# A change to a kernel

A Trainium2 kernel in raw Bass. Each change is traced through the code before it is run; then its result is given, and at the end why.

## The inputs

From the reference program:

~~~python
D_MODEL = 1024
BATCH = 1
SEQ = 512
DEPTH = 2
DEC_BATCH = 8
DEC_SEQ = 16
PAST_LEN = 512
CHUNK = 64
N_AB = (DEPTH + 1) // 2
N_ATT = DEPTH // 2
D_A = D_MODEL // 2
HEAD_A = 64
H_A = D_A // HEAD_A
DECAY_LORA = 64
AAA_LORA = 64
GATE_LORA = 128
A_COLS = 3 * D_A + DECAY_LORA + AAA_LORA + GATE_LORA
LNX_EPS = 64e-5
D_B = D_MODEL - D_A
GROUP_CH = 16
N_GROUPS = D_B // GROUP_CH
P_STATE = 64
AB_COLS = A_COLS + D_B
HEAD_DIM = 64
N_HEADS = D_MODEL // HEAD_DIM
N_KV = 4
GQ = N_HEADS // N_KV
WINDOW = 128
WIN_CHUNKS = WINDOW // CHUNK
WIN_BUF = min(WINDOW, PAST_LEN)
QKV_COLS = (N_HEADS + 2 * N_KV) * HEAD_DIM
SCALE = HEAD_DIM ** -0.5
D_FF = 4 * D_MODEL
RMS_EPS = 1e-6
kernel_name = 'hybrid_rwkv7_s5_swa_stream_step'
~~~

The reference program's inputs, by name, type and shape:

~~~text
x_prompt: float32 [1, 512, 1024]
x_sample: float32 [8, 16, 1024]
state_rwkv: float32 [1, 8, 8, 64, 64]
state_shift: float32 [1, 8, 1792]
state_ssm_re: float32 [1, 8, 32, 64]
state_ssm_im: float32 [1, 8, 32, 64]
cache_k: float32 [1, 8, 128, 4, 64]
cache_v: float32 [1, 8, 128, 4, 64]
norm_mix: float32 [2, 1024]
norm_ffn: float32 [2, 1024]
ab_w_in: float32 [1, 1024, 2304]
ab_mu: float32 [1, 1792]
rwkv_w0: float32 [1, 512]
rwkv_w2: float32 [1, 64, 512]
rwkv_a0: float32 [1, 512]
rwkv_a2: float32 [1, 64, 512]
rwkv_g2: float32 [1, 128, 512]
rwkv_k_k: float32 [1, 512]
rwkv_k_a: float32 [1, 512]
rwkv_r_k: float32 [1, 8, 64]
rwkv_lnx_w: float32 [1, 512]
rwkv_lnx_b: float32 [1, 512]
s5_lam_re: float32 [1, 32, 64]
s5_lam_im: float32 [1, 32, 64]
s5_log_dt: float32 [1, 32]
s5_b_re: float32 [1, 32, 64, 16]
s5_b_im: float32 [1, 32, 64, 16]
s5_c_re: float32 [1, 32, 16, 64]
s5_c_im: float32 [1, 32, 16, 64]
s5_d: float32 [1, 512]
s5_w_glu: float32 [1, 512, 512]
ab_w_out: float32 [1, 1024, 1024]
att_w_qkv: float32 [1, 1024, 1536]
att_q_norm: float32 [1, 64]
att_k_norm: float32 [1, 64]
att_sinks: float32 [1, 16]
att_w_out: float32 [1, 1024, 1024]
ffn_w1: float32 [2, 1024, 4096]
ffn_w2: float32 [2, 4096, 1024]
~~~

## The kernel

This version passes the check below. Parts that the changes do not touch are left out, as marked.

~~~python
from contextlib import ExitStack
import concourse.bass as bass
from concourse import mybir
F32 = mybir.dt.float32
F32R = mybir.dt.float32r
ALU = mybir.AluOpType
ACT = mybir.ActivationFunctionType
AX = mybir.AxisListType
P = 128
D = 1024
KT = D // P
NP_TOK, NB, ST = 512, 8, 16
T = NP_TOK + NB * ST
HALF = T // 2
NPAIR = 4
A_TILES = 14
# ... lines 17 to 23 left out
SLOT = 2048
# ... lines 25 to 31 left out
N_IN, N_OUT, N_FF, N_QKV = 9, 4, 8, 6
SLOTS = N_IN + N_OUT + 4 * N_FF + N_QKV + N_OUT + 4 * N_FF
# ... lines 34 to 54 left out
def hybrid_step(nc, xT, w, prm, cst, shift, w2a2, g2, wglu, bc5, h05, s0, ckT, cv, cko, cvo,
                y, o_shift, o_srw, o_prw, o_s5p, o_s5s, o_kv, o_ck, o_cv):
    with ExitStack() as ctx:
# ... lines 58 to 61 left out
        WR = sb("WR", [P, 2, SLOT])
# ... lines 63 to 74 left out
        WH = sb("WH", [P, 2, SLOT], F32R)
        WL = sb("WL", [P, 2, SLOT], F32R)
# ... lines 77 to 82 left out
        with ExitStack() as c3:
# ... lines 84 to 120 left out
            WG = WR[:, 0].rearrange("p (k c) -> p k c", k=4)
# ... lines 122 to 124 left out
                return Z[:, 4 + p, 0:T]
            def KAPPA(p):
                return Z[:, 8 + p, 0:T]
        with ExitStack() as c7:
            sb("OUT_HI", [P, 6, T], F32, c7)
            EEA = sb("EEA", [P, 2, T], F32, c7)
            sb("OUT_LO", [P, 6, T], F32, c7)
            KSA = sb("KSA", [P, 2, NB, KEYS], F32, c7)
            Q = sb("Q", [P, 8, T], F32, c7)
            KR = sb("KR", [P, 2, T], F32, c7)
            VP = sb("VP", [P, 2, CH + T], F32, c7)
            KD = sb("KD", [P, 4, NP_TOK], F32, c7)
            sb("REST", [P, 2 * KT * T - 8 * T - 2 * T - 2 * (CH + T) - 4 * NP_TOK], F32, c7)
            KSB = sb("KSB", [P, 1, NB, KEYS], F32, c7)
            EEB = sb("EEB", [P, 2, T], F32, c7)
        XF = X[:, :, :].rearrange("p k t -> p (k t)")
        UC = XF[:, 0:2560].rearrange("p (a g c) -> p a g c", a=4, g=8)
        CLA = XF[:, 2560:3712].rearrange("p (i j t c) -> p i j t c", i=2, j=4, t=L5 + 1)
        TOE = XF[:, 3712:4736].rearrange("p (g c) -> p g c", g=8)
        GS5 = XF[:, 4736:4864]
        BBP = XF[:, 4864:5120].rearrange("p (i j c) -> p i j c", i=2, j=4)
        UD, YD = [nc.dram_tensor(n, (4, P, T), F32, kind="Internal").ap() for n in ("u_rows", "y_rows")]
        GD = nc.dram_tensor("g_rows", (4, P, P), F32, kind="Internal").ap()
        VS = XF[:, 1024:3072].rearrange("p (n c) -> p n c", n=NB)
        VW = XF[:, 3072:5120].rearrange("p (n c) -> p n c", n=NCH)
        PT = VP[:, :, :].rearrange("p i t -> p (i t)")[:, 0:1024].rearrange("p (g q) -> p g q", g=8)
        XD = nc.dram_tensor("x_spill", (P, KT, T), F32, kind="Internal").ap()
        sc_flat = SC[:, 2:4].rearrange("p a t -> p (a t)")
        RQ = sc_flat[:, 1024:1104].rearrange("p (k c) -> p k c", k=4)
        SM = sc_flat[:, 1104:1200].rearrange("p (u a g) -> p u a g", u=2, a=6)
        SPL = CS[:, C_PS * P:C_PS * P + 256]
        QS = sc_flat[:, 0:1024].rearrange("p (k b c) -> p k b c", k=4, b=NB)
        QSV = sc_flat[:, 0:1024].rearrange("p (k b a t) -> p k b a t", k=4, b=NB, a=2)
        def CL(j5):
            return CLB if j5 % 2 else CLA
        def KS(kv):
            return KSA[:, kv % 2] if kv < 3 else KSB[:, 0]
        def ee(i):
            return (EEA if i < N_EARLY else EEB)[:, i % 2]
        def o_tiles(i, x):
            kv, t = i // KV_UNITS, i % KV_UNITS
            return PS[:, 7, 0:256].rearrange("p (a q) -> p a q", a=2), x[:, 2 * kv:2 * kv + 2, t * P:(t + 1) * P]
        def LO(p):
            return Z[:, 4 + p, 0:T]
        def LC(p):
            return Z[:, 8 + p, 0:T]
        LS, ARS = O0, [AR2, AR1]
        def prm_col(name, i=0):
            return PR[:, PRM[name][0] + i:PRM[name][0] + i + 1]
        def prm_cols(name):
            return PR[:, PRM[name][0]:PRM[name][0] + PRM[name][1]]
        def cstt(i):
            return CS[:, i * P:(i + 1) * P]
        IDN, ONES, BD = cstt(C_ID), cstt(C_ONE), cstt(C_BD)
        I64 = CS[:, C_I64:C_I64 + 64]
        RST = CS[:, C_RST:C_RST + T]
        RSTD = CS[:, C_RST:C_RST + T]
        ROWM = CS[:, C_ROW:C_ROW + 4]
        MASK16 = CS[:, C_M16:C_M16 + 16]
        def half_mask(at):
            return CS[:, at:at + 64]
        def prompt_cols(ap2d):
            return ap2d[:, 0:NP_TOK].rearrange("p (c t) -> p t c", t=L5)
        def sample_cols(ap2d, h):
            return ap2d[:, NP_TOK:T].rearrange("p (b h t) -> p h t b", h=2, t=L5)[:, h]
        def sem(name):
            return ctx.enter_context(nc.semaphore(name))
# ... lines 192 to 198 stand in the diff
        sq_added = sem("sq_added")
        sq_ready, norm_sum, rms_ready = sem("sq_ready"), sem("norm_sum"), sem("rms_ready")
        xn_hi, xn_lo = sem("xn_hi"), sem("xn_lo")
        h_hi, h_lo = sem("h_hi"), sem("h_lo")
        dve_seq, act_seq = sem("dve_seq"), sem("act_seq")
        u_relayout = [sem(f"u_relayout{a}") for a in range(4)]
        ud_out = [sem(f"ud_out{a}") for a in range(4)]
        glu_w_in, s5_in = sem("glu_w_in"), sem("s5_in")
        yd_out, y_relayout = sem("yd_out"), [sem(f"y_relayout{a}") for a in range(4)]
        s5_arg, s5_fn = sem("s5_arg"), sem("s5_fn")
        m1t_ready, m1_transposed, m1_ready = sem("m1t_ready"), sem("m1_transposed"), sem("m1_ready")
        bb_ready, bbp_ready, cl_ready = sem("bb_ready"), sem("bbp_ready"), sem("cl_ready")
        g5_done, gs5_evac, gd_out, toe_in = sem("g5_done"), sem("gs5_evac"), sem("gd_out"), sem("toe_in")
        xs_done, xs_evac, hs_ready = sem("xs_done"), sem("xs_evac"), sem("hs_ready")
        y5_done, g_sq, g_arg, g_tanh, g_out = sem("y5_done"), sem("g_sq"), sem("g_arg"), sem("g_tanh"), sem("g_out")
        glu_done, glu_tanh, glu_out = sem("glu_done"), sem("glu_tanh"), sem("glu_out")
        z_edge, zl_ready, lora_w_in, s0_in = sem("z_edge"), sem("zl_ready"), sem("lora_w_in"), sem("s0_in")
        srw_stored, prw_stored = sem("srw_stored"), sem("prw_stored")
        ln_inv, ln_spread, ln_scaled = sem("ln_inv"), sem("ln_spread"), sem("ln_scaled")
        rwkv_zeros, bonus_in = sem("rwkv_zeros"), sem("bonus_in")
        mixed, lora_act, wa_done, wa_act = sem("mixed"), sem("lora_act"), sem("wa_done"), sem("wa_act")
        kk_sq, kk_sum, kk_norm = sem("kk_sq"), sem("kk_sum"), sem("kk_norm")
        kk_inv, kk_spread, b_ready, bk_ready = sem("kk_inv"), sem("kk_spread"), sem("b_ready"), sem("bk_ready")
        pool_seq, g2_in = sem("pool_seq"), sem("g2_in")
        cs_ready, decay_exp, feat_ready = sem("cs_ready"), sem("decay_exp"), sem("feat_ready")
        bonus_sum, bonus_ready = sem("bonus_sum"), sem("bonus_ready")
        tr_done, tok_ready, gram_done, gm_ready = sem("tr_done"), sem("tok_ready"), sem("gram_done"), sem("gm_ready")
        lv_done, u0_done, u0_ready = sem("lv_done"), sem("u0_done"), sem("u0_ready")
        lx_done, xm_ready, lt_done = sem("lx_done"), sem("xm_ready"), sem("lt_done")
        tt_first, tt_ready = sem("tt_first"), sem("tt_ready")
        au_done, au_ready, ro_done, rt_ready, o0_ready = (sem("au_done"), sem("au_ready"), sem("ro_done"),
                                                          sem("rt_ready"), sem("o0_ready"))
        um_ready, gh_done, gh_ready = sem("um_ready"), sem("gh_done"), sem("gh_ready")
        gs_done, gs_ready, se_done, se_ready = sem("gs_done"), sem("gs_ready"), sem("se_done"), sem("se_ready")
        st_done, st_ready = sem("st_done"), sem("st_ready")
        oo_done, o_ready, ln_sum, oc_ready, ln_sq, ln_sd, ab_out = (sem("oo_done"), sem("o_ready"), sem("ln_sum"),
                                                                   sem("oc_ready"), sem("ln_sq"), sem("ln_sd"),
                                                                   sem("ab_out"))
        qk_inv, qk_spread = sem("qk_inv"), sem("qk_spread")
        qk_sq, qk_sum, qk_rms, qk_ready = sem("qk_sq"), sem("qk_sum"), sem("qk_rms"), sem("qk_ready")
        v_pad, kd_ready, cache_in, vw_tr, vw_ready = (sem("v_pad"), sem("kd_ready"), sem("cache_in"), sem("vw_tr"),
                                                      sem("vw_ready"))
        qs_ready, ks_ready, ks_in = sem("qs_ready"), sem("ks_ready"), sem("ks_in")
        x_spilled = sem("x_spilled")
        sc_done, sm_sub, sm_exp, sm_p = sem("sc_done"), sem("sm_sub"), sem("sm_exp"), sem("sm_p")
        pt_tr, pt_ready, pv_done, o_hi, o_lo = sem("pt_tr"), sem("pt_ready"), sem("pv_done"), sem("o_hi"), sem("o_lo")
        stored = sem("stored")
        AO = N_IN + N_OUT + 4 * N_FF + N_QKV
        block = ctx.enter_context(nc.Block())
        def sequencer(eng, s):
            n = [0]
            def o(ins):
                n[0] += 1
                ins.then_inc(s, 1)
                eng.wait_ge(s, n[0])
            return o
        stages, at = {}, 0
        for name, n in (("in", N_IN), ("out", N_OUT), ("up00", N_FF), ("dn00", N_FF), ("up01", N_FF), ("dn01", N_FF),
                        ("qkv", N_QKV), ("ao", N_OUT), ("up10", N_FF), ("dn10", N_FF), ("up11", N_FF), ("dn11", N_FF)):
            stages[name] = (at, n)
            at += n
        assert at == SLOTS
        def unit0(name):
            return 2 * stages[name][0]
        def end_unit(name):
            return 2 * sum(stages[name])
        NORM_UNIT = {1: lambda k: unit0("out") + k + 1, 2: lambda k: unit0("dn01") + 2 * k + 2,
                     3: lambda k: unit0("ao") + k + 1}
        NORM_AT = {0: 0, 1: 2, 2: 3, 3: 4}
        GROUPS = [(0, 1), (2, 3), (4,)]
        BANK = [0, 2, 4]
        LEVELS = [5, 5, 3]
        LV_PAIR = sum(LEVELS)
        TOK_ORDER, TOK_BANK = [4, 0, 1, 2, 3], [4, 5, 4, 5, 4]
        NST = NCH - 1
        def place(t):
            return (t // 2, t % 2, 2) if t < 4 else (2, 0, 1)
        def gm_at(t, hh, a):
            g, i, n = place(t)
            return 1024 * g + 256 * (hh * n + i) + 64 * a
        def tt_at(t, a, hh):
            g, i, n = place(t)
            return 512 * g + 256 * i + 128 * a + 64 * hh
        def xm_at(t, hh):
            g, i, n = place(t)
            return 256 * g + 128 * i + 64 * hh
        def group_tokens(ap2d, g):
            t0, n = GROUPS[g][0], len(GROUPS[g])
            return ap2d[:, t0 * P:(t0 + n) * P].rearrange("p (i c k) -> p i c k", c=2, k=64)
        def group_banks(g, at):
            n = len(GROUPS[g])
            return PS[:, BANK[g]:BANK[g] + 2, at:at + 64 * n].rearrange("p c (i k) -> p i c k", k=64)
        def wa_bank(p, low):
            return 2 * low if p == 0 else 6
        def kk_bank(p):
            return 5 if p == 0 else 7
        def kk_back_bank(p):
            return 0 if p == 0 else 6
        def bonus_bank(p):
            return 2 if p == 0 else 6
        def ln_bank(p):
            return 4 if p == NPAIR - 1 else 6
        def active(l):
            return [g for g in range(3) if LEVELS[g] > l]
        def lvn(p, l, g):
            return p * LV_PAIR + sum(len(active(m)) for m in range(l)) + active(l).index(g)
        @block.sync
        def _(sp):
            for k in range(KT):
                if k == 1:
                    sp.dma_start(PR[:, :], prm).then_inc(params_in, 16)
                    sp.dma_start(WR[:, 0], w[0]).then_inc(w_in[0], 16)
                sp.dma_start(X[:, k], xT[:, k]).then_inc(x_in[k], 16)
            sp.dma_start(CS[:, 0:C_RST], cst[:, 0:C_RST]).then_inc(cst_in, 16)
            sp.dma_start(WR[:, 1], w[1]).then_inc(w_in[1], 16)
            def load(i):
                for r in range(2):
# ... lines 316 to 322 stand in the diff
                sp.dma_start(GD[j5], GS5).then_inc(gd_out, 16)
                sp.wait_ge(gd_out, 16 * (j5 + 1))
                if j5 > 0:
                    sp.wait_ge(y5_done, j5)
                rows = GD[j5].rearrange("(g c) x -> c g x", c=16)
                for n in range(L5):
                    sp.dma_start(TOE[16 * (7 - n):16 * (8 - n), :, 16 * n:P], rows[:, :, 0:P - 16 * n]).then_inc(toe_in, 16)
            load_in(2)
            load_in(3)
            load_in(4)
            load_in(5)
            toeplitz(0)
            load_in(6)
            load_in(7)
            toeplitz(1)
            toeplitz(2)
# ... lines 339 to 345 stand in the diff
                sp.dma_start(YD[a], UC[:, a].rearrange("p g c -> p (g c)")).then_inc(yd_out, 16)
                sp.wait_ge(yd_out, 16 * (a + 1))
            for a in range(4):
                rows = YD[a].rearrange("(t c) (g n) -> g c t n", c=16, g=8)
                for g in range(8):
                    sp.dma_start(UF[16 * g:16 * g + 16, a], rows[g]).then_inc(y_relayout[a], 16)
            for k in range(KT):
                sp.dma_start(X[:, k], xT[:, k]).then_inc(x_in[k], 16)
            sp.wait_ge(glu_done, 4)
            sp.dma_start(WR[:, 0], w[N_IN + 1]).then_inc(w_in[0], 16)
            sp.wait_ge(w_split, 2 * N_IN + 2)
            sp.dma_start(WR[:, 1], w[N_IN + 2]).then_inc(w_in[1], 16)
            with sp.Fori((N_IN + 3) // 2, SLOTS // 2) as i:
                load(i)
            if SLOTS % 2:
                sp.wait_ge(w_split, 2 * (SLOTS - 2))
                sp.dma_start(WR[:, 0], w[SLOTS - 1]).then_inc(w_in[0], 16)
        @block.gpsimd
# ... lines 364 to 376 stand in the diff
                zp = Z[:, tile, 1 + NP_TOK:ZW].rearrange("p (b t) -> p b t", b=NB)
                ds_ = dst[:, NP_TOK:T].rearrange("p (b t) -> p b t", b=NB)
                gt(dst[:, 0:NP_TOK], Z[:, tile, 0:NP_TOK], Z[:, tile, 1:1 + NP_TOK], S_)
                o(gt(ds_, zp[:, :, 0:ST], zp[:, :, 1:1 + ST], S_))
                o(gt(dst, dst, prm_col("mu", tile).broadcast_to((P, T)), M))
                gt(dst[:, 0:NP_TOK], dst[:, 0:NP_TOK], Z[:, tile, 1:1 + NP_TOK], A)
                return gt(ds_, ds_, zp[:, :, 1:1 + ST], A)
            def beta_kappa(p):
                pool.wait_ge(b_ready, p + 1)
                pool.wait_ge(decay_exp, p + 1)
                gt(BETA, TP[:, 3], TP[:, 1], M).then_inc(bk_ready, 1)
                gt(KAPPA(p), RKV[:, 1], TP[:, 1], M).then_inc(bk_ready, 1)
            def masked(a, src):
                four = (P, 4, 2, 64)
                return gt(TM3[:, a].rearrange("p b (h k) -> p b h k", h=2), src.unsqueeze(1).broadcast_to(four),
                          ROWM.unsqueeze(2).unsqueeze(3).broadcast_to(four), M).then_inc(um_ready, 1)
            def rwkv():
                pool.wait_ge(mixed, 2)
                mix(0, RKV[:, 0])
                mix(8, RKV[:, 2]).then_inc(mixed, 1)
                pool.wait_ge(y5_done, 4)
                pool.wait_ge(stored, 16 * 5)
                pool.wait_ge(mixed, 3)
                nc.gpsimd.memset(SG[:, 0], 0.0).then_inc(rwkv_zeros, 1)
                beta_kappa(0)
                for p in range(NPAIR):
                    pool.wait_ge(tr_done, 5 * p + 5)
                    if p + 1 < NPAIR:
                        pool.wait_ge(bonus_ready, p + 1)
                        mix(4 + p + 1, RKV[:, 1]).then_inc(mixed, 1)
                        mix(p + 1, RKV[:, 0])
                        mix(8 + p + 1, RKV[:, 2]).then_inc(mixed, 1)
                    pool.wait_ge(tok_ready, 5 * p + 1)
                    masked(0, TOK[:, 4, 0].rearrange("p (h k) -> p h k", h=2))
                    masked(2, TOK[:, 4, 2].rearrange("p (h k) -> p h k", h=2))
                    pool.wait_ge(au_ready, 3 * p + 1)
                    masked(1, AU[:, 4, :, 1])
                    if p + 1 < NPAIR:
                        beta_kappa(p + 1)
# ... lines 416 to 429 stand in the diff
            if SLOTS % 2:
                split(0, SLOTS // 2, True)
        @block.tensor
        def _(pe):
            mm, tr = nc.tensor.matmul, nc.tensor.transpose
            def norm(L):
                if L == 0:
                    pe.wait_ge(cst_in, 16)
                pe.wait_ge(sq_added, (KT - 1) * (L + 1))
                for h in range(2):
                    last = mm(PS[:, 4 + h, 0:HALF], ONES, SC[:, 3, h * HALF:(h + 1) * HALF], start=True, stop=True)
                last.then_inc(norm_sum, 1)
            def xn_wait(n):
                def wait(k):
                    pe.wait_ge(xn_hi, n * KT + k + 1)
                    pe.wait_ge(xn_lo, n * KT + k + 1)
                return wait
            def slot_as_ready(name, xh, xl, kt, wait, order, L=None):
                s0 = stages[name][0]
                pe.wait_ge(w_split, 2 * s0 + 2)
                wh = WH[:, s0 % 2].rearrange("p (k c) -> p k c", k=kt)
                wl = WL[:, s0 % 2].rearrange("p (k c) -> p k c", k=kt)
                if s0 > 0:
                    pe.wait_ge(unit_evac, 2 * s0)
                for n, k in enumerate(order):
                    wait(n)
                    for j in range(2):
                        for h in (range(2) if kt == KT else [j]):
                            out = PS[:, 2 * j + (h if kt == KT else 0), 0:HALF]
                            cols = slice(h * HALF, (h + 1) * HALF)
                            wc = slice(j * P, (j + 1) * P) if kt == KT else slice(0, P)
                            mm(out, wh[:, k, wc], xh[:, k, cols], start=(n == 0), stop=False)
                            mm(out, wh[:, k, wc], xl[:, k, cols], start=False, stop=False)
                            last = mm(out, wl[:, k, wc], xh[:, k, cols], start=False, stop=(n == kt - 1))
                        if n == kt - 1:
                            last.then_inc(unit_done, 1)
                    if L is not None and n == (KT - 1 if L == 0 else 2):
                        norm(L)
# ... lines 468 to 474 stand in the diff
                    bank = first[j] if first else 2 * j
                    if name == "in" and i == 2:
                        pe.wait_ge(unit_evac, j + 1)
                    elif bank < 4:
                        pe.wait_ge(unit_evac, 2 * i + (2 * s0 + j - 1))
                    if bank == 4:
                        pe.wait_ge(rms_ready, 1)
                    for h in (range(2) if kt == KT else [j]):
                        out = PS[:, bank + (h if kt == KT else 0), 0:HALF]
                        cols = slice(h * HALF, (h + 1) * HALF)
                        wc = slice(j * P, (j + 1) * P) if kt == KT else slice(0, P)
                        for k in range(kt):
                            mm(out, wh[:, k, wc], xh[:, k, cols], start=(k == 0), stop=False)
                            mm(out, wh[:, k, wc], xl[:, k, cols], start=False, stop=False)
                            last = mm(out, wl[:, k, wc], xh[:, k, cols], start=False, stop=(k == kt - 1))
                            if h == 1 and k == kt - 1 and between:
                                last.then_inc(unit_done, 1)
                            if between:
                                between(48 * j + 24 * h + 3 * k + 3)
                    if not between:
                        last.then_inc(unit_done, 1)
            def stage(name, xh, xl, kt, wait=None, order=None, L=None):
                if wait:
                    slot_as_ready(name, xh, xl, kt, wait, order or range(kt), L)
                    slot(name, 1, 1, xh, xl, kt)
                with pe.Fori(1 if wait else 0, stages[name][1] // 2) as i:
                    for u in range(2):
                        slot(name, 2 * i + u, u, xh, xl, kt)
            def s5_transposes(j5):
                pe.wait_ge(m1t_ready, j5 + 1)
                if j5 > 0:
                    pe.wait_ge(gs5_evac, j5)
                    pe.wait_ge(xs_evac, 2 * j5)
                for ri in range(2):
                    for j in range(4):
                        last = tr(PS[:, 4 + ri, j * P:(j + 1) * P], M1T[:, ri, j], IDN)
                    last.then_inc(m1_transposed, 1)
            def s5_ends(j5):
                pe.wait_ge(u_relayout[j5], 16 * L5)
                pe.wait_ge(m1_ready, 2 * j5 + 2)
                for ri in range(2):
                    for j in range(4):
                        for g in range(2):
                            q = slice(64 * g, 64 * g + 64)
                            last = mm(PS[q, 4 + ri, j * NC5:(j + 1) * NC5], M1[:, ri, j, q], UC[:, j5, 4 * g + j],
                                      start=True, stop=True)
                    last.then_inc(xs_done, 1)
            def s5_kernel(j5):
                pe.wait_ge(cl_ready, j5 + 1)
                pe.wait_ge(bbp_ready, j5 + 1)
                pe.wait_ge(xs_evac, 2 * j5 + 1)
                for j in range(4):
                    for ri in range(2):
                        last = mm(PS[32 * j:32 * j + 32, 4, 0:P], BBP[:, ri, j],
                                  CL(j5)[:, ri, j, 0:L5].rearrange("p t c -> p (t c)"), start=(ri == 0), stop=(ri == 1))
                last.then_inc(g5_done, 1)
            def s5_y(j5):
                pe.wait_ge(toe_in, 16 * L5 * (j5 + 1))
                pe.wait_ge(hs_ready, j5 + 1)
                if j5 > 0:
                    pe.wait_ge(g_out, j5)
                for j in range(4):
                    for g in range(2):
                        q, out = slice(64 * g, 64 * g + 64), PS[:, 6 + g, j * NC5:(j + 1) * NC5]
                        mm(out, TOE[:, 2 * j + g], UC[:, j5, 4 * g + j], start=True, stop=False)
                        for ri in range(2):
                            last = mm(out, CL(j5)[q, ri, j, 1:1 + L5].rearrange("p t c -> p (t c)"), HS[q, ri, j],
# ... lines 542 to 986 left out
            def ao_part(j, ks):
                s0 = stages["ao"][0]
                wh = WH[:, s0 % 2].rearrange("p (k c) -> p k c", k=KT)
                wl = WL[:, s0 % 2].rearrange("p (k c) -> p k c", k=KT)
                wc = slice(j * P, (j + 1) * P)
                for k in ks:
# ... lines 993 to 998 left out
                    if k == KT - 1:
                        last.then_inc(unit_done, 1)
            def qkv_attention():
# ... lines 1002 to 1007 left out
                pe.wait_ge(w_split, 2 * AO + 2)
# ... lines 1009 to 1034 left out
                with pe.Fori(1, N_OUT // 2) as i:
# ... lines 1036 to 1049 left out
            for i in range(2, N_IN):
# ... lines 1051 to 1061 left out
        def _(act):
# ... lines 1063 to 1148 left out
            def in_stage():
# ... lines 1150 to 1177 left out
                act.wait_ge(unit_evac, 2 * N_IN)
# ... lines 1179 to 1233 left out
            def tiles(p):
# ... lines 1235 to 1247 left out
                act.dma_start(S0[:, :, :], s0[p]).then_inc(s0_in, 16)
# ... lines 1249 to 1293 left out
            def hidden(name, hidx):
                u0, b = unit0(name), FF_TILES * hidx
                if hidx % 2 == 1:
                    act.wait_ge(unit_done, u0)
                act.wait_ge(unit_evac, u0)
                with act.Fori(0, FF_TILES // 2) as i:
# ... lines 1300 to 1352 left out
            def qkv_attention():
# ... lines 1354 to 1369 left out
                for q in range(UNITS + 1):
# ... lines 1371 to 1385 left out
                    if q == 15:
                        act.wait_ge(unit_done, end_unit("qkv"))
# ... lines 1388 to 1417 left out
        def _(dve):
# ... lines 1419 to 1421 left out
            M, A, S_ = ALU.mult, ALU.add, ALU.subtract
# ... lines 1423 to 1426 left out
            def norm_low(L, n, k):
# ... lines 1428 to 1431 left out
                stt(xl[:, k], X[:, k], prm_col("g", 8 * L + k), xh[:, k].bitcast(F32), M, S_).then_inc(xn_lo, 1)
# ... lines 1433 to 1436 left out
            def evac_in(u):
                dve.wait_ge(unit_done, u + 1)
# ... lines 1439 to 1463 left out
            def cmul(outs, a, b, tmp):
# ... lines 1465 to 1468 left out
                for r_out, i_out, pick in outs:
                    tt(r_out, pick(tmp[0]), pick(tmp[1]), S_)
# ... lines 1471 to 1509 left out
            def s5_inputs():
# ... lines 1511 to 1522 left out
                o(tt(s[14], s[14], s[15], S_))
# ... lines 1524 to 1546 left out
            def s5_powers(j5):
# ... lines 1548 to 1559 left out
                tt(m1t[0], t[0], t[1], S_)
                tt(m1t[1], t[2], t[3], A).then_inc(m1t_ready, 1)
                dve.wait_ge(m1t_ready, j5 + 1)
            def s5_outs(j5):
# ... lines 1564 to 1575 left out
                tt(CL(j5)[:, 0].rearrange("p j t c -> p (j t c)"), TM[:, 0, 0:n], TM[:, 1, 0:n], S_)
                stt(CL(j5)[:, 1].rearrange("p j t c -> p (j t c)"), TM[:, 2, 0:n], -1.0, TM[:, 3, 0:n], M, S_).then_inc(cl_ready, 1)
                dve.wait_ge(cl_ready, j5 + 1)
            def s5_kernel(j5):
                dve.wait_ge(g5_done, j5 + 1)
                if j5 > 0:
                    dve.wait_ge(gd_out, 16 * j5)
                stt(GS5[:, 0:16], MASK16, prm_col("d5", j5), PS[:, 4, 0:16], M, A)
                v.tensor_copy(GS5[:, 16:P], PS[:, 4, 16:P]).then_inc(gs5_evac, 1)
            def s5_samples(j5):
                pr = slice(4 * j5, 4 * j5 + 4)
                two = (P, 2, 4, NB)
                p8 = [PW[:, ri, pr, L5:L5 + 1].unsqueeze(1).broadcast_to(two) for ri in range(2)]
                a, b = [TM[:, 2 * i:2 * i + 2, 512:512 + 4 * NB].rearrange("p i (j b) -> p i j b", j=4) for i in range(2)]
                v.tensor_copy(HS[:, :, :, NCP:NCP + NB], HB[:, :, 0, pr])
                for h in range(2):
                    tt(a, HB[:, :, h, pr], p8[0], M)
                    o(tt(b, HB[:, :, h, pr], p8[1], M))
                    tt(a[:, 0], a[:, 0], b[:, 1], S_)
                    o(tt(a[:, 1], a[:, 1], b[:, 0], A))
                    xs = XS[:, :, :, NCP + h * NB:NCP + (h + 1) * NB]
                    if h == 0:
                        tt(HS[:, :, :, NCP + NB:NCP + 2 * NB], a, xs, A)
                    o(tt(HB[:, :, h + 1, pr], a, xs, A))
            def s5_states(j5):
                pr = slice(4 * j5, 4 * j5 + 4)
                both = (P, 2, 4, NCP)
                dve.wait_ge(xs_evac, 2 * j5 + 2)
                e = [ET[:, ri, pr].unsqueeze(1).broadcast_to(both) for ri in range(2)]
                a, b = [TM[:, 2 * i:2 * i + 2, 0:4 * NCP].rearrange("p i (j c) -> p i j c", j=4) for i in range(2)]
                x = XS[:, :, :, 0:NCP]
                tt(a, x, e[0], M)
                o(tt(b, x, e[1], M))
                tt(a[:, 0], a[:, 0], b[:, 1], A)
                o(tt(a[:, 1], a[:, 1], b[:, 0], S_))
                rho = RHO[:, :, :].rearrange("p j c -> p (j c)")
                for i in range(2):
                    last = v.tensor_tensor_scan(TM[:, 2 + i, 0:4 * NCP], rho, TM[:, i, 0:4 * NCP], 0.0, M, A)
                o(last)
                tt(a, b, e[0], M)
                o(tt(HS4, b, e[1], M))
                if j5 > 0:
                    dve.wait_ge(y5_done, j5)
                for ri, op in ((0, S_), (1, A)):
                    tt(HS[:, ri, :, 1:NCP], a[:, ri, :, 0:NCP - 1], HS4[:, 1 - ri, :, 0:NCP - 1], op)
                    tt(HE[:, ri, pr], a[:, ri, :, NCP - 1], HS4[:, 1 - ri, :, NCP - 1], op)
                s5_samples(j5)
                v.engine_nop().then_inc(hs_ready, 1)
            def mix(tile, dst):
                zp = Z[:, tile, 1 + NP_TOK:ZW].rearrange("p (b t) -> p b t", b=NB)
                ds_ = dst[:, NP_TOK:T].rearrange("p (b t) -> p b t", b=NB)
                tt(dst[:, 0:NP_TOK], Z[:, tile, 0:NP_TOK], Z[:, tile, 1:1 + NP_TOK], S_)
                o(tt(ds_, zp[:, :, 0:ST], zp[:, :, 1:1 + ST], S_))
                stt(dst[:, 0:NP_TOK], dst[:, 0:NP_TOK], prm_col("mu", tile), Z[:, tile, 1:1 + NP_TOK], M, A)
                return stt(ds_, ds_, prm_col("mu", tile), zp[:, :, 1:1 + ST], M, A)
            def mix_first():
                dve.wait_ge(unit_evac, 2 * N_IN)
                v.tensor_copy(ZL[:, :, 0:1], Z[:, :, NP_TOK:NP_TOK + 1])
                o(v.tensor_copy(ZL[:, :, 1:1 + NB], Z[:, :, 1 + NP_TOK:ZW].rearrange("p a (b t) -> p a b t", b=NB)[:, :, :, ST]))
                v.engine_nop().then_inc(zl_ready, 1)
                mix(12, TL[:, 0])
                mix(13, TL[:, 1]).then_inc(mixed, 1)
                mix(4, RKV[:, 1]).then_inc(mixed, 1)
            def gelu_arg(j5):
                dve.wait_ge(g_sq, j5 + 1)
                gq = GQ.rearrange("p i j c -> p i (j c)")
                stt(gq, gq, 1.0, PS[:, 6:8, 0:4 * NC5], A, M).then_inc(g_arg, 1)
            def gelu_out(j5):
# ... lines 1644 to 1649 stand in the diff
                v.memset(TOE[:, :, :], 0.0)
                o(v.memset(BBP[:, :, :, :], 0.0))
                next(tables)
                rstd(0)
                next(tables)
                next(tables)
                evac_in(0)
# ... lines 1657 to 1662 stand in the diff
                next(turns)
# ... lines 1664 to 1675 stand in the diff
                dve.wait_ge(ud_out[1], 16)
                o(v.memset(HS[:, :, :, 0:1], 0.0))
# ... lines 1678 to 1683 stand in the diff
                s5_powers(2)
                gelu_arg(0)
# ... lines 1686 to 1701 stand in the diff
                gelu_arg(2)
                s5_kernel(3)
                gelu_out(2)
                evac_in(15)
                s5_states(3)
                gelu_arg(3)
                evac_in(16)
                gelu_out(3)
                evac_in(17)
                mix_first()
            def glu(j):
                dve.wait_ge(glu_tanh, j + 1)
                stt(GO[j], GO[j], 1.0, UF[:, j].rearrange("p t c -> p (t c)"), A, M).then_inc(glu_out, 1)
            def decay_sums(p):
                T1, T2, T3 = [TP[:, a] for a in range(3)]
                dve.wait_ge(wa_act, 2 * p + 1)
                if p > 0:
                    dve.wait_ge(bk_ready, 2 * p)
                else:
                    dve.wait_ge(rst_in, 16)
                o(ts(T1, T3, 1.0, -0.5 * EXPM05, A, M))
                o(v.tensor_tensor_scan(T2, RST, T1, 0.0, M, A))
                tt(T1, T2, T1, S_).then_inc(cs_ready, 1)
            def rates(p):
                K, T4 = RKV[:, 1], TP[:, 3]
                dve.wait_ge(wa_act, 2 * p + 2)
                dve.wait_ge(mixed, 2 * p + 3)
                o(ts(T4, T4, 0.5, 0.5, M, A))
                ts(KAPPA(p), K, prm_col("k_k", p), None, M)
                o(ts(BETA, T4, -1.0, prm_col("k_a", p), A, M))
                o(stt(K, BETA, 1.0, K, A, M))
            def bonus_terms(p):
                stt(BO[p % 2], RKV[:, 0], prm_col("r_k", p), RKV[:, 1], M, M).then_inc(bonus_in, 1)
            def kk_inverse(p):
                dve.wait_ge(kk_norm, p + 1)
                o(ts(KN[:, 0:10], KN[:, 0:10], 1e-12, None, ALU.max))
                o(v.reciprocal(KN[:, 0:10], KN[:, 0:10]))
                v.tensor_copy(TP[:, 4].rearrange("p (a c) -> p a c", c=64),
                              KN[:, 0:10].unsqueeze(2).broadcast_to((P, 10, 64))).then_inc(kk_inv, 1)
            def kk_scale(p):
                T4, T5, bank = TP[:, 3], TP[:, 4], kk_back_bank(p)
                dve.wait_ge(kk_spread, p + 1)
                o(tt(T5, PS[:, bank:bank + 2, :].rearrange("p a c -> p (a c)")[:, 0:T], KAPPA(p), M))
                tt(T4, T5, T4, M).then_inc(b_ready, 1)
            def reads_in(p):
                T1, T3, T5 = TP[:, 0], TP[:, 2], TP[:, 4]
                if p == 0:
                    dve.wait_ge(rwkv_zeros, 1)
                dve.wait_ge(decay_exp, p + 1)
                five = lambda ap: ap.rearrange("p (a t) -> p a t", a=5)
                stt(ARS[p % 2][:, :, 0], five(T5), -1.0, five(T1), M, M)
                o(tt(ARS[p % 2][:, :, 1], five(RKV[:, 0]), five(T3), M))
                v.tensor_copy(PEND[:, p % 2, 0:NCH], T3[:, CH - 1:NP_TOK:CH])
                v.tensor_copy(PEND[:, p % 2, NCH:NCH + NB], T3[:, NP_TOK + ST - 1:T:ST]).then_inc(feat_ready, 1)
            def bonus(p):
                dve.wait_ge(bonus_sum, p + 1)
                tt(h2(BO[p % 2]), halves(bonus_bank(p)), h2(RKV[:, 2]), M).then_inc(bonus_ready, 1)
            def finish_1(p):
                dve.wait_ge(oo_done, p + 1)
                dve.wait_ge(o0_ready, p + 1)
                tt(h2(LO(p)), halves(6), h2(O0), A).then_inc(o_ready, 1)
            def finish_2(p):
                dve.wait_ge(ln_sum, 3 * p + 1)
                stt(h2(LC(p)), halves(ln_bank(p)), -1.0 / 64, h2(LO(p)), M, A).then_inc(oc_ready, 1)
            def finish_3(p):
                dve.wait_ge(ln_sd, p + 1)
                o(v.reciprocal(KN[:, 10:20], KN[:, 10:20]))
# ... lines 1769 to 1945 left out
            def ab_low(k):
                dve.wait_ge(xn_hi, KT + AB_ORDER.index(k) + 1)
                if k < 4:
                    tt(XLB[:, k], Z[:, k, 0:T], XHB[:, k].bitcast(F32), S_).then_inc(xn_lo, 1)
                else:
                    hi = XHB[:, k].bitcast(F32)
                    stt(prompt_cols(XLB[:, k]), GO5[k - 4][:, :, 0:NCP], 0.25, prompt_cols(hi), M, S_)
                    for h in range(2):
                        last = stt(sample_cols(XLB[:, k], h), GO5[k - 4][:, :, NCP + h * NB:NCP + (h + 1) * NB], 0.25,
                                   sample_cols(hi, h), M, S_)
                    last.then_inc(xn_lo, 1)
            def add_tiles(name, L):
                dve.wait_ge(unit_evac, unit0(name))
                for k in range(KT):
                    u = unit0(name) + k
                    dve.wait_ge(unit_done, u + 1)
# ... lines 1962 to 1968 left out
            def add_halves_norm(name, L):
                u0 = unit0(name)
                dve.wait_ge(unit_evac, u0)
                for k in range(KT):
                    for j in range(2):
                        dve.wait_ge(unit_done, u0 + 2 * k + j + 1)
# ... lines 1975 to 1977 left out
            def add_halves(name):
                u0 = unit0(name)
                dve.wait_ge(unit_evac, u0)
                with dve.Fori(0, KT) as i:
                    for j in range(2):
                        dve.wait_ge(unit_done, 2 * i + (u0 + j + 1))
                        xk = X[:, bass.ds(i, 1), j * HALF:(j + 1) * HALF].rearrange("p a t -> p (a t)")
                        tt(xk, PS[:, 2 * j, 0:HALF], xk, A).then_inc(unit_evac, 1)
            def hidden(name, hidx):
                u0, b = unit0(name), FF_TILES * hidx
                with dve.Fori(0, FF_TILES // 2) as i:
                    for j in range(2):
                        dve.wait_ge(unit_done, 2 * i + (u0 + j + 1))
# ... lines 1991 to 1993 left out
                        tt(HL[:, m].rearrange("p a t -> p (a t)"), SC[:, 2 + j],
                           HH[:, m].rearrange("p a t -> p (a t)").bitcast(F32), S_).then_inc(h_lo, 1)
# ... lines 1996 to 2010 left out
            def qkv_evac(j):
                u0, tile = unit0("qkv"), QKV_TILES[j]
                dve.wait_ge(unit_done, u0 + j + 1)
# ... lines 2014 to 2023 left out
            def new_keys(kv):
                if kv == 2:
                    dve.wait_ge(sc_done, KV_UNITS)
                if kv == 3:
                    dve.wait_ge(unit_done, end_unit("qkv"))
# ... lines 2029 to 2045 left out
            def less_max(i):
# ... lines 2047 to 2059 left out
                tt(sm[2], sm[1], sink, S_).then_inc(sm_sub, 1)
# ... lines 2061 to 2066 left out
            def out_low(i):
# ... lines 2068 to 2070 left out
                tt(dst, ps, hi.bitcast(F32), S_).then_inc(o_lo, 1)
            def qkv_attention():
                dve.wait_ge(unit_done, unit0("qkv"))
# ... lines 2074 to 2156 left out
def kernel(**inputs):
# ... lines 2158 to 2172 left out
    w_in = up(np.concatenate([w_ab[:, :A_TILES * P], w_ab[:, A_TILES * P + order]], axis=1))[[6, 7, 8, 0, 2, 4, 1, 3, 5]]
    slots = [w_in, up(x["ab_w_out"][0][np.concatenate([np.arange(512), 512 + order])])]
# ... lines 2175 to 2199 left out
    s0 = x["state_rwkv"][0].reshape(NB, NPAIR, 2, 64, 64).transpose(1, 2, 4, 0, 3)
# ... lines 2201 to 2204 left out
    arrays = dict(
# ... lines 2206 to 2208 left out
        s0=s0.reshape(NPAIR, P, NB, 64), ckT=ckT, cv=cv[:, 64:].reshape(NB, 64, 256).transpose(1, 0, 2),
# ... lines 2210 to 2232 left out
~~~

## The check

Each version is built for the chip and then run in the instruction-level simulator with its race detector on. The run must end, and the outputs must be finite and agree with the reference within bounds. A version can fail by a data race, a semaphore race, a deadlock, NaN or inf, wrong values, a read of memory that it has not written, or a refusal by the build. The simulator fills memory that was never written with NaN and refuses most reads of bytes that still belong to an earlier tile.

## Change 1, to the kernel above

~~~diff
--- before.py
+++ after.py
@@ -192,7 +192,7 @@
         params_in, cst_in, rst_in = sem("params_in"), sem("cst_in"), sem("rst_in")
         x_in = [sem(f"x_in{k}") for k in range(KT)]
         w_in = [sem("w_in0"), sem("w_in1")]
-        w_split = sem("w_split")
+        w_split, w_low = sem("w_split"), sem("w_low")
         wh_in = [sem("wh_in0"), sem("wh_in1")]
         unit_done = sem("unit_done")
         unit_evac = sem("unit_evac")
@@ -316,7 +316,7 @@
                     sp.wait_ge(w_split, 4 * i + (2 * r - 2))
                     sp.dma_start(WR[:, r], w[bass.ds(2 * i + r, 1)].rearrange("a p c -> p (a c)")).then_inc(w_in[r], 16)
             def load_in(n):
-                sp.wait_ge(w_split, 2 * n - 2)
+                sp.wait_ge(*((w_split, 2 * n - 2) if n < 4 else (w_low, n - 3)))
                 sp.dma_start(WR[:, n % 2], w[n]).then_inc(w_in[n % 2], 16)
             def toeplitz(j5):
                 sp.wait_ge(gs5_evac, j5 + 1)
@@ -339,7 +339,7 @@
             load_in(8)
             toeplitz(3)
             load_in(9)
-            sp.wait_ge(w_split, 2 * N_IN)
+            sp.wait_ge(w_low, N_IN - 2)
             sp.dma_start(WG, wglu).then_inc(glu_w_in, 16)
             for a in range(4):
                 sp.wait_ge(g_out, a + 1)
@@ -364,13 +364,13 @@
         def _(pool):
             def wslot(i):
                 return w[i] if isinstance(i, int) else w[bass.ds(i, 1)].rearrange("a p c -> p (a c)")
-            def split(r, k, reused):
+            def split(r, k, reused, n=2):
                 if reused:
                     pool.wait_ge(unit_done, 4 * k + (2 * r - 2))
                 pool.dma_start(WH[:, r], wslot(2 * k + r)).then_inc(wh_in[r], 16)
                 pool.wait_ge(w_in[r], 16 * k + 16)
                 pool.wait_ge(wh_in[r], 16 * k + 16)
-                nc.gpsimd.tensor_tensor(WL[:, r], WR[:, r], WH[:, r].bitcast(F32), ALU.subtract).then_inc(w_split, 2)
+                nc.gpsimd.tensor_tensor(WL[:, r], WR[:, r], WH[:, r].bitcast(F32), ALU.subtract).then_inc(w_split, n)
             o = sequencer(pool, pool_seq)
             gt, M, A, S_ = nc.gpsimd.tensor_tensor, ALU.mult, ALU.add, ALU.subtract
             def mix(tile, dst):
@@ -416,14 +416,14 @@
             split(0, 0, False)
             split(1, 0, False)
             pool.wait_ge(cst_in, 16)
-            with pool.Fori(1, N_IN // 2) as i:
-                for r in range(2):
-                    split(r, i, True)
-            split(0, N_IN // 2, True)
+            for n in range(2, N_IN):
+                pool.wait_ge(unit_done, 2 * n - 2)
+                pool.dma_start(WH[:, n % 2], w[n]).then_inc(wh_in[n % 2], 16)
             rwkv()
             pool.wait_ge(gh_done, 2 * NPAIR)
             pool.wait_ge(ro_done, NPAIR)
-            split(1, N_IN // 2, True)
+            pool.wait_ge(w_low, N_IN - 2)
+            split(1, N_IN // 2, True, 2 * N_IN - 2)
             with pool.Fori(N_IN // 2 + 1, SLOTS // 2) as i:
                 for r in range(2):
                     split(r, i, True)
@@ -468,7 +468,7 @@
             def slot(name, i, u, xh, xl, kt, first=None, between=None):
                 s0 = stages[name][0]
                 par = (s0 + u) % 2
-                pe.wait_ge(w_split, 2 * i + 2 * (s0 + 1))
+                pe.wait_ge(*((w_low, i - 1) if name == "in" and i > 1 else (w_split, 2 * i + 2 * (s0 + 1))))
                 wh = WH[:, par].rearrange("p (k c) -> p k c", k=kt)
                 wl = WL[:, par].rearrange("p (k c) -> p k c", k=kt)
                 for j in range(2):
@@ -1644,6 +1644,11 @@
                 dve.wait_ge(g_tanh, j5 + 1)
                 stt(UC[:, j5].rearrange("p (i j) c -> p i (j c)", i=2), GT.rearrange("p i j c -> p i (j c)"), 1.0,
                     PS[:, 6:8, 0:4 * NC5], A, M).then_inc(g_out, 1)
+            def low_part(n):
+                r, k = n % 2, n // 2
+                dve.wait_ge(w_in[r], 16 * k + 16)
+                dve.wait_ge(wh_in[r], 16 * k + 16)
+                tt(WL[:, r], WR[:, r], WH[:, r].bitcast(F32), S_).then_inc(w_low, 1)
             def in_stage(steps):
                 tables, inputs, turns = steps, s5_inputs(), s5_turns()
                 dve.wait_ge(xn_lo, KT)
@@ -1657,6 +1662,7 @@
                 next(turns)
                 next(tables)
                 evac_in(1)
+                low_part(2)
                 evac_in(2)
                 next(inputs)
                 next(inputs)
@@ -1664,12 +1670,14 @@
                 next(turns)
                 next(turns)
                 evac_in(3)
+                low_part(3)
                 evac_in(4)
                 s5_outs(0)
                 s5_powers(0)
                 evac_in(5)
                 next(turns)
                 next(turns)
+                low_part(4)
                 evac_in(6)
                 s5_powers(1)
                 next(turns)
@@ -1678,6 +1686,7 @@
                 o(v.memset(RHO[:, :, 0:1], 0.0))
                 evac_in(7)
                 s5_kernel(0)
+                low_part(5)
                 evac_in(8)
                 s5_states(0)
                 s5_outs(1)
@@ -1686,16 +1695,19 @@
                 evac_in(9)
                 gelu_out(0)
                 s5_kernel(1)
+                low_part(6)
                 evac_in(10)
                 s5_states(1)
                 evac_in(11)
                 s5_powers(3)
+                low_part(7)
                 evac_in(12)
                 s5_outs(2)
                 gelu_arg(1)
                 s5_kernel(2)
                 evac_in(13)
                 s5_states(2)
+                low_part(8)
                 evac_in(14)
                 gelu_out(1)
                 s5_outs(3)
~~~

### Trace

1. The hunks in order.
 - A semaphore `w_low` is added beside `w_split`.
 - `load_in(n)` waits `w_low >= n-3` for n >= 4. The `WG` load waits `w_low >= N_IN-2` = 7.
 - `split` gains an increment argument `n=2`.
 - Pool's loop over slots 2..8 becomes only `unit_done` waits plus `WH` DMAs. The split of slot 9 waits `w_low >= 7` and adds 2*9-2 = 16.
 - PE `slot` waits `w_low >= i-1` for "in" with i > 1.
 - DVE gains `low_part(n)`, which writes `WL[:, n%2]`, called for n = 2..8 inside `in_stage`.

2. Counts of `w_split`. `split(0,0)` and `split(1,0)` bring it to 2 and 4. `load_in(2)` waits 2, `load_in(3)` waits 4, and slot 1 waits 2*1+2*(0+1) = 4, all met. The next increment is at slot 9: 4+16 = 20. The "out" stage waits 2*9+2 = 20, and SP waits 2*N_IN+2 = 20 before loading slot 11. Later splits add 2 each, as the later waits expect. No printed wait asks for a value from 5 to 19 any more: the old `2 * N_IN` wait and the in-stage waits moved to `w_low`.

3. Counts of `w_low`. The calls run in the order 2,3,...,8 on one engine, so `low_part(n)` makes it n-1. PE slot 2 waits 1, slot 5 waits 4, slot 8 waits 7: each is exactly that slot's low part. `load_in(4)` waits 1, which is `low_part(2)`, the last reader of `WR[:,0]`. `load_in(8)` waits 5, which is `low_part(6)`. `load_in(9)` waits 6, which is `low_part(7)`. `WG`, which lies in `WR[:,0]`, waits 7, which is `low_part(8)`. Every reuse of `WR` sits behind its reader.

4. Can a `WH` DMA overwrite bytes still read? Slot n reuses the half of slot n-2, with units 2n-4 and 2n-3, so `unit_done >= 2n-2` covers PE: n=2 gives 2, n=5 gives 8, n=8 gives 14. The old formula 4k+2r-2 gives the same. The new reader is DVE's `low_part(n-2)`. PE's slot n-2 waited on `w_low` for that very part before its matmuls, so `unit_done` implies that read is over. For n=2 and 3 the earlier reader is Pool's own subtract, covered through `w_split`, the slot's matmuls and `unit_done`. This holds.

5. Who writes `WL` and when? `low_part(n)` writes the half that PE read in slot n-2. It waits `wh_in[r] >= 16k+16`, and that DMA was issued only after `unit_done >= 2n-2`. The calls also follow `evac_in(2n-3)`, whose own wait is `unit_done >= 2n-2`: `low_part(2)` after `evac_in(1)`, `low_part(5)` after `evac_in(7)`, `low_part(8)` after `evac_in(13)`. The writer before was Pool (slots 0 and 1), ordered by `w_split` through PE. Slot 9 returns to Pool: it waits `w_low >= 7`, then `unit_done >= 4*4+2-2` = 16, so slot 7's matmuls and `low_part(7)` are both over.

6. Semaphore race on the DMA counters? Pool no longer waits on `wh_in` between DMAs, so could DMAs of slots 2 and 4 be in flight together on `wh_in[0]`? The DMA skill page warns that such increments can mix. Slot 4's DMA waits `unit_done >= 6`, which needs slot 2, which needs `w_low >= 1`, which needs `wh_in[0] >= 32` already met. The same chain orders later pairs. For `w_in`, `load_in(4)` waits on `low_part(2)`, which waited `w_in[0] >= 32`. Values agree at the end: slot 9 needs 16*4+16 = 80, from slots 1,3,5,7,9, on both `w_in[1]` and `wh_in[1]`.

7. Deadlock between DVE and PE: DVE now blocks inside its ordered program. PE slot n, j=0, already waits `unit_evac >= 2n-1`, which is `evac_in(2n-2)`. Each `low_part(n)` stands before that call: 3 before 4, 4 before 6, 5 before 8, 6 before 10, 7 before 12, 8 before 14. So for n >= 3 with banks below 4, `w_low` adds no later PE dependence on DVE. Slot 2 is special: j=0 waited only for `evac_in(0)`, and now needs `low_part(2)` after `evac_in(1)`. `evac_in(1)` needs `unit_done >= 2`, slot 0. Between stand `next(turns)` and `next(tables)`; their bodies and slot 2's `between` callbacks are left out, so no printed line makes them wait on slot 2.

8. Deadlock through SP: its queue is `load_in(2..5)`, `toeplitz(0)`, `load_in(6)`, `load_in(7)`, `toeplitz(1)`, `toeplitz(2)`, `load_in(8)`.
 - `low_part(5)` needs only `load_in(5)`, ahead of `toeplitz(0)`, which waits `low_part(3)`.
 - `low_part(6)` needs `toeplitz(0)` to finish issuing; that waits `gs5_evac >= 1`, from `s5_kernel(0)`, earlier on DVE.
 - `load_in(7)` waits `w_low >= 4`, from `low_part(5)`, earlier than `low_part(7)`.
 - `low_part(8)` needs `toeplitz(2)`: `gs5_evac >= 3` from `s5_kernel(2)`, earlier on DVE, and `y5_done >= 2`. DVE's `gelu_arg(1)` waits `g_sq >= 2`, which by its name follows `y5`, although its ACT body is left out. Also, `s5_y(1)` needs only `hs_ready` 2, `g_out` 1 and `toe_in` of `toeplitz(1)`, all earlier. The old slot 8 likewise needed `load_in(8)`, so `s5_y(1)` comes before slot 8 on PE, and slot 7 needs `unit_evac` only up to 14, from `evac_in(13)`.
 No cycle appears.

9. Legality and values. `tt(WL, WR, WH.bitcast(F32), S_)` has SBUF operands all starting at partition 0, so the Vector skill page's hang over inputs in different quadrants does not apply. The F32R output matches the form DVE already uses for `HL` and `XLB`. Operands and order equal Pool's subtract. The casting DMA stays on Pool, where casts belong. `i` for "in" is a Python int from `range(2, N_IN)`, and the short circuit keeps register values out of `i > 1`. The low part has no DVE successor that reads it, so no same-engine read hazard is added.

10. Pool's early entry to `rwkv()`: it first waits `mixed >= 2`, set by `mix_first` after every evacuation and every `low_part`. Nothing starts before its data. `w_low >= 7` is then already met.

11. Weighing: the riskiest new access is DVE's write of `WL` over a half PE was reading, closed by `dve.wait_ge(wh_in[r], 16 * k + 16)` behind Pool's `unit_done` wait. The residual risk is the left-out bodies around slot 2. The forecast is a pass.

Verdict before the run: it passes the check (chance of passing: 89 in 100).

### Result

The version passed the check. It also gave the right result on a Trainium2 chip.

## Why change 1 passed

A near version failed with a semaphore race:

~~~text
SemaphoreRace: DVE (I-10790) increments semaphore 113:w_split from 4 to 6 and is not ordered after SP (I-67)'s wait for it >= 4, which can be met by Pool (I-223) (incremented it to 4) and also by this update: on hardware the wait may pass after either.
~~~

From that version to this one (the hunks that bear on the fault; 3 others are left out):

~~~diff
--- before.py
+++ after.py
@@ -193,5 +193,5 @@
         x_in = [sem(f"x_in{k}") for k in range(KT)]
         w_in = [sem("w_in0"), sem("w_in1")]
-        w_split = sem("w_split")
+        w_split, w_low = sem("w_split"), sem("w_low")
         wh_in = [sem("wh_in0"), sem("wh_in1")]
         unit_done = sem("unit_done")
@@ -317,5 +317,5 @@
                     sp.dma_start(WR[:, r], w[bass.ds(2 * i + r, 1)].rearrange("a p c -> p (a c)")).then_inc(w_in[r], 16)
             def load_in(n):
-                sp.wait_ge(w_split, 2 * n - 2)
+                sp.wait_ge(*((w_split, 2 * n - 2) if n < 4 else (w_low, n - 3)))
                 sp.dma_start(WR[:, n % 2], w[n]).then_inc(w_in[n % 2], 16)
             def toeplitz(j5):
@@ -423,5 +423,6 @@
             pool.wait_ge(gh_done, 2 * NPAIR)
             pool.wait_ge(ro_done, NPAIR)
-            split(1, N_IN // 2, True)
+            pool.wait_ge(w_low, N_IN - 2)
+            split(1, N_IN // 2, True, 2 * N_IN - 2)
             with pool.Fori(N_IN // 2 + 1, SLOTS // 2) as i:
                 for r in range(2):
@@ -468,5 +469,5 @@
                 s0 = stages[name][0]
                 par = (s0 + u) % 2
-                pe.wait_ge(w_split, 2 * i + 2 * (s0 + 1))
+                pe.wait_ge(*((w_low, i - 1) if name == "in" and i > 1 else (w_split, 2 * i + 2 * (s0 + 1))))
                 wh = WH[:, par].rearrange("p (k c) -> p k c", k=kt)
                 wl = WL[:, par].rearrange("p (k c) -> p k c", k=kt)
@@ -1648,5 +1649,5 @@
                 dve.wait_ge(w_in[r], 16 * k + 16)
                 dve.wait_ge(wh_in[r], 16 * k + 16)
-                tt(WL[:, r], WR[:, r], WH[:, r].bitcast(F32), S_).then_inc(w_split, 2)
+                tt(WL[:, r], WR[:, r], WH[:, r].bitcast(F32), S_).then_inc(w_low, 1)
             def in_stage(steps):
                 tables, inputs, turns = steps, s5_inputs(), s5_turns()
~~~

The weak place is `w_split`. SP's `load_in(3)` waits for it at 2*3-2 = 4, meaning that Pool's `split(1, 0, False)` has finished reading `WR[:,1]`.

The near version ended `low_part` with `.then_inc(w_split, 2)`. The message reports the race: SP's wait for 4 could be met by Pool's increment to 4 and also by DVE's from 4 to 6, which is not ordered after the wait, nor, by the printed waits, after Pool's increment to 4. The DVE instruction is likely `low_part(2)`. It waits on `w_in[0]` and `wh_in[0]`, neither of which records SP passing that wait or Pool's second subtract completing.

Here `low_part` ends with `.then_inc(w_low, 1)`, so printed `w_split` increments come from Pool alone and `w_low` ones from DVE alone. The waits inside the stage move with it: `load_in` from slot 4 takes `n - 3`, and PE from slot 2 takes `i - 1`.

Pool's next `w_split` increment is 2*9-2 = 16, from 4 to 20, after `pool.wait_ge(w_low, N_IN - 2)`, which is 7. Reaching 7 includes `low_part(3)`, which needed `w_in[1] >= 32` from `load_in(3)`. SP's wait for 4 had therefore passed.

The trace in hindsight. The forecast was right. Steps 2 and 3 decided it: their values recount, 4+16 = 20 for `w_split` and n-1 after `low_part(n)` for `w_low`. Step 3 noted that every `w_low` increment comes from one engine, but neither step asked whether another engine's increment could meet an earlier `w_split` wait, and step 6 put the semaphore-race question only to the DMA counters, so the risk that failed the near version was closed in fact but never named. Step 7 rested on left-out callbacks and generator bodies, and step 8 in part on an unseen ACT body judged by the name `g_sq`. The passing run settles the deadlock doubts for the simulator, and the correct chip run shows completion there.

To carry over. When part of a semaphore's increments moves to another engine, check for every earlier wait whether the new engine's increment can also meet it without being ordered after it or after the increments that it counted. Count the values on both semaphores after such a separation, including the jump that rejoins the old numbering.
